# A change to a kernel

A Trainium2 kernel in raw Bass. Each change is traced through the code before it is run; then its result is given, and at the end why.

## The inputs

From the reference program:

~~~python
D_MODEL = 1024
BATCH = 1
SEQ = 256
DEPTH = 2
CHUNK = 64
N_META = 16
ROPE_THETA = 10000.0
EPS = 1e-6
A_HEADS = 4
A_DK = 128
A_DV = 128
A_CONV = 4
B_HEADS = 4
B_DH = 128
IDX_HEADS = 8
IDX_DIM = 64
TOPK_MAX = 256
TOPK_DIV = 4
Q_BLOCK = 64
D_FF = 2816
FFN_CONV = 3
A_WIDTH = A_HEADS * A_DV
B_WIDTH = B_HEADS * B_DH
IN_SPLITS = (A_HEADS * A_DK, A_HEADS * A_DK, A_WIDTH, A_WIDTH, A_HEADS, A_HEADS,
             B_WIDTH, B_DH, B_DH, IDX_HEADS * IDX_DIM, IDX_DIM, IDX_HEADS)
IN_COLS = sum(IN_SPLITS)
SPLIT_POINTS = tuple(int(c) for c in np.cumsum(IN_SPLITS)[:-1])
BLOCK = 128
A_HEADS_2 = 8
A_HEAD_DIM = 64
A_WIDTH_2 = A_HEADS_2 * A_HEAD_DIM
DILATED = ((128, 1), (512, 4), (2048, 16))
B_WIDTH_2 = D_MODEL - A_WIDTH_2
SCONV_WIDTH = 3
IN_SPLITS_2 = (A_WIDTH_2, A_WIDTH_2, A_WIDTH_2, B_WIDTH_2, B_WIDTH_2, B_WIDTH_2)
IN_WIDTH = sum(IN_SPLITS_2)
RET_HEADS = 4
RET_KDIM = D_MODEL // RET_HEADS
RET_VDIM = 2 * D_MODEL // RET_HEADS
RET_CHUNK = 128
def setup_inputs(seed=0):
    out = dict(first_inputs(seed))
    for name, value in second_inputs(seed + 1).items():
        if name != "x":
            out[name + "_2"] = value
    return out
def setup_inputs(seed=0):
    import zlib
    import numpy as np
    out = dict(_drawn_inputs(seed))
    spreads = {}
    factors = {'a_out_norm': 3.113,
     'q_norm': 5.896,
     'k_norm': 7.864,
     'even_q_gain_2': 8.0,
     'even_k_gain_2': 8.0,
     'odd_norm_2': 3.732,
     'ret_gn_gain_2': 7.271,
     'ffn_norm_2': 3.486}
    for name, (base, spread) in spreads.items():
        noise = np.random.default_rng([zlib.crc32(name.encode()), seed]).standard_normal(out[name].shape)
        drawn = base * np.exp(spread * noise) if base else spread * noise
        out[name] = __import__('jax').numpy.asarray(drawn.astype(out[name].dtype))
    for name, factor in factors.items():
        out[name] = (out[name] * factor).astype(out[name].dtype)
    return out
~~~

## The kernel

This version passes the check below. Parts that the changes do not touch are left out, as marked.

~~~python
import math
from contextlib import ExitStack
import numpy as np
import concourse.bass as bass
from concourse import mybir
F32 = mybir.dt.float32
F32R = mybir.dt.float32r
ACT = mybir.ActivationFunctionType
ALU = mybir.AluOpType
AX = mybir.AxisListType.X
ds = bass.ds
P = 128
# ... lines 13 to 15 left out
SEQ = 256
META = 16
T = META + SEQ
# ... lines 19 to 32 left out
KEYS = [at + n for at, n in TB]
UPPER = (4, 5, 6)
SYSTEMS = 4 * (2 * (P // META) + 1)
PANEL = 256
# ... lines 37 to 52 left out
def constants():
    f = np.float32
    p = np.arange(P)
    parts, at = [], {}
    def put(name, a):
        at[name] = sum(x.shape[1] for x in parts)
# ... lines 59 to 104 left out
    return {"arrays": {"c1": first, "c2": second}, "places": (first_at, at, first.shape[1], second.shape[1])}
# ... lines 106 to 119 left out
        self.eng, self.sem, self.base, self.n = eng, sem, 0, 0
# ... lines 121 to 124 left out
    def wait(self, n=None):
# ... lines 126 to 146 left out
)
PLACE.update(plan_aux(JOBS2)[0])
PER = {
# ... lines 150 to 156 stand in the diff
    "gates": 12, "y": 8, "yh": 4, "yl": 4,
    "tap": 2 * 11, "gate_silu": 2 * 11, "ah": 2 * 11, "al": 2 * 11,
    "act_own": 0, "dve_own": 0,
# ... lines 160 to 167 stand in the diff
    ctx = ExitStack()
    consts_at1, consts_at2, n1, n2 = places
    with ctx:
        sem = {name: ctx.enter_context(nc.semaphore(name)) for name in PER if name not in ("panel_in", "lin_read")}
        for name in ("ident_in", "gain_in", "x_in0", "x_in1", "x_in2", "x_in3", "ones_in", "tables_in", "rates_loaded", "zeroed", "blank", "scratch", "gains_in", "gains2_in", "par_in", "stored", "cleared", "pe_stood", "dve_stood", *SECOND):
# ... lines 173 to 177 left out
        lin = [ctx.enter_context(nc.psum_tensor(f"lin{i}", [P, 512], F32)) for i in range(4)]
# ... lines 179 to 181 left out
        def tile(name, shape, at, dt=F32):
            size = 4 * int(np.prod(shape[1:]))
            assert at % 32 == 0 and at + size <= nc.sbuf_usable_end, (name, at + size - nc.sbuf_usable_end)
            return nc.alloc_sbuf_tensor_at(name, shape, dt, offset=at), (at + size + 31) // 32 * 32
# ... lines 186 to 232 left out
        sq_att, _ = tile("sq_att", [P, 5, T], mixer_tail + 8 * DC * T)
        rnq, _ = tile("rnq", [P, 4, T], mt_at)
        rnk, _ = tile("rnk", [P, 4, T], q_at)
        rnb, _ = tile("rnb", [P, 5, T], mixer_tail + 8 * DC * T)
# ... lines 237 to 239 left out
        sq_ik, _ = tile("sq_ik", [P, T], mixer_tail + 8 * DC * T + 4 * 5 * T)
        U, s_at = tile("U", [SYSTEMS, META, META], y_at)
        prod, s_at = tile("prod", [SYSTEMS, 512], s_at)
        part, s_at = tile("part", [SYSTEMS, 64], s_at)
        zero, _ = tile("zero", [P, 4, P], ml_at)
# ... lines 245 to 250 stand in the diff
            return bass.AP(t, 0, [[n, n], [(n + 1) * n, 4], [1, n]])
        def diagonal(t, b):
            n = TB[b][1]
            return bass.AP(t, 0, [[META * n + META, 4 * (n // META)], [n, META], [1, META]])
        def systems(t, b):
            p0 = (64, 0, 32)[b]
            return t[p0:p0 + 4 * (TB[b][1] // META)]
        HALF = P // 2
# ... lines 259 to 265 left out
        rno, _ = tile("rno", [P, 4, T], a_at)
# ... lines 267 to 305 left out
        root_late, o = tile("root_late", [P, T], o)
        root_q, r_at = tile("root_q", [P, T], a_at)
        root_k, r_at = tile("root_k", [P, T], r_at)
# ... lines 309 to 315 left out
        xg, f_at = tile("xg", [P, 2, T], f_at)
# ... lines 317 to 319 left out
        c2, _ = tile("c2", [P, n2], x_at)
# ... lines 321 to 332 left out
        rne, e_at = tile("rne", [P, 8, SEQ], e_at)
        roots_e = sqe[:, 0:2, :].rearrange("p c t -> p (c t)")
# ... lines 335 to 341 left out
        rn4, _ = tile("rn4", [P, 4, SEQ], o_at)
        roots_w = sq16[:, 3, :]
# ... lines 344 to 377 left out
        def at(name, l, n):
            return l * PER[name] + n
# ... lines 380 to 389 left out
        def full(name, l, it=0):
            b, n, step = PLACE[name]
            return aux_full[b], l * AUX_PER[b] + n + it * step
        def read(name, l, it=0, back=0):
# ... lines 394 to 476 left out
                pe.wait_ge(sem["xh"], 4 * g + pair + 1)
# ... lines 478 to 480 left out
                pe.wait_ge(sem["xl"], 4 * g + pair + 1)
# ... lines 482 to 487 left out
            pe.wait_ge(sem["xh"], 4 * g + late + 1)
            product(wH, 1, late)
            product(wL, 1, late)
            pe.wait_ge(sem["xl"], 4 * g + late + 1)
# ... lines 492 to 521 left out
        def _(sp):
# ... lines 523 to 535 left out
            def parameters():
                sp.dma_start(par[:, 0:DEPTH, :], a["gains"][:, 0:DEPTH, :]).then_inc(sem["gains_in"], 16)
                for n, name in enumerate(("dt_bias", "a_log")):
                    sp.dma_start(rates[:, :, 4 * n:4 * n + 4], a[name].unsqueeze(0).to_broadcast([P, DEPTH, 4])).then_inc(sem["rates_loaded"], 16)
            def layer(l):
# ... lines 541 to 560 left out
                def swapped(to, x):
                    for q in range(4):
                        p0, p1 = 32 * q, 32 * (q ^ 1)
                        sp.dma_start(to[p0:p0 + 32], x[p1:p1 + 32]).then_inc(sem["swapped"], 16)
# ... lines 565 to 571 left out
                for b in range(3):
                    n = TB[b][1]
                    sp.dma_start(bass.AP(logits[b], 0, [[n, 4], [1, n]]), iab[NARROW - 4:NARROW, tok(b)]).then_inc(sem["rates_out"], 16)
                sp.wait_ge(sem["rates_out"], at("rates_out", l, 48))
                for b in range(3):
                    sp.dma_start(systems(beta, b), bass.AP(logits[b], 0, [[META, 4 * (TB[b][1] // META)], [1, META]])).then_inc(sem["rates_in"], 16)
# ... lines 578 to 583 left out
                sp.wait_ge(sem["att_unit"], at("att_unit", l, 1))
# ... lines 585 to 662 left out
            def store(c0, n, rnd):
                for c in range(c0, c0 + n):
                    sp.wait_ge(lin_read[c % 4], rnd)
                sp.dma_start(out[:, c0:c0 + n, :], hT[:, c0:c0 + n, META:T]).then_inc(sem["stored"], 16)
# ... lines 667 to 670 left out
            sp.wait_ge(sem["stored"], 4 * 16)
        @block.gpsimd
        def _(pool):
            def squares_added(sq, counter, n0):
                for pair in (1, 2):
                    pool.wait_ge(sem[counter], n0 + pair + 1)
                    if pair == 2:
                        pool.wait_ge(sem["sqs"], next_sum[0])
                    nc.gpsimd.tensor_tensor(sq[:, 0:2, :], sq[:, 0:2, :], sq[:, 2 * pair:2 * pair + 2, :], ALU.add).then_inc(sem["sqs"], 1)
                    next_sum[0] += 1
# ... lines 681 to 690 stand in the diff
                    middle = (early + n1) // 2
                    for q, cols in enumerate((slice(early, middle), slice(middle, n1))):
                        pool.wait_ge(sem["panel_done"], 2 * (q + 1) + 2)
# ... lines 694 to 698 left out
                        for t in (za[b], zx[b]):
                            pool.dma_start(by_token(t, b), zero[:, :, :]).then_inc(sem["scratch"], 16)
                else:
# ... lines 702 to 715 stand in the diff
                cols = slice(q * n2 // 4, (q + 1) * n2 // 4)
# ... lines 717 to 730 stand in the diff
        def _(pe):
            def begin(name, l, it=0):
# ... lines 733 to 745 left out
            def mean_square(name, l, which, ts):
                g, ps = 2 * l + which - 1, begin(name, l)
                pe.wait_ge(sem["sq"], at("sq", l, 4 * (which - 1) + 4))
                pe.wait_ge(sem["sqs"], 3 * g)
# ... lines 750 to 752 left out
            def layer(l):
# ... lines 754 to 781 left out
                multiply(pe, m0 + 5, 0, r0 + 5, [(0, slice(0, NARROW), [(k, nH[:, k, :], nL[:, k, :]) for k in range(DC)])], T, rows_=NARROW)
                pe.wait_ge(sem["sq_heads"], at("sq_heads", l, 2))
# ... lines 784 to 788 left out
                def turned(name, x, p0, n, there):
                    ps = begin(name, l)
                    pe.wait_ge(*there)
                    for b in range(3):
                        t = nc.tensor.transpose(ps[0:TB[b][1], b * n:(b + 1) * n], x[p0:p0 + n, tok(b)], ident[p0:p0 + n, p0:p0 + n])
# ... lines 794 to 797 left out
                pe.wait_ge(sem["sq_ik"], at("sq_ik", l, 1))
                mm(begin("sik", l)[:, 0:T], ones, sq_ik[:, :]).then_inc(filled("sik"), 1)
# ... lines 800 to 815 left out
                def keys_and_queries(b):
                    n = TB[b][1]
                    pe.wait_ge(sem["qk_unit"], at("qk_unit", l, 2))
# ... lines 819 to 876 left out
                pe.wait_ge(sem["sq_att"], at("sq_att", l, 1))
# ... lines 878 to 885 left out
                            pe.wait_ge(sem["silu"], at("silu", l, 3))
# ... lines 887 to 1029 left out
            def multiply_tok(m, s, rnd):
                pe.wait_ge(sem["whi"], 4 * m + 2 * s + 2)
                for j in range(2):
                    pe.wait_ge(lin_read[2 * s + j], rnd)
                    to, rows_ = lin[2 * s + j][:, 0:PANEL], slice(j * P, j * P + P)
# ... lines 1035 to 1047 left out
                pe.wait_ge(sem["sqs"], 3 * (2 * DEPTH + which - 1))
# ... lines 1049 to 1058 left out
                                lambda pair: (sem["nh2"], 4 * (which - 1) + pair + 1), lambda pair: (sem["nl2"], 4 * (which - 1) + pair + 1))
# ... lines 1060 to 1065 left out
                    pe.wait_ge(sem["al2"], FC * (which // 2 - 1) + k0 + n)
# ... lines 1067 to 1081 left out
            pe.wait_ge(sem["nl2"], 4)
# ... lines 1083 to 1094 left out
                pe.wait_ge(sem["epn"], 1 + j)
# ... lines 1096 to 1117 left out
            pe.wait_ge(sem["esq"], 2)
# ... lines 1119 to 1124 left out
            pe.wait_ge(sem["eunit"], 2)
# ... lines 1126 to 1144 left out
            pe.wait_ge(sem["nl2"], 12)
# ... lines 1146 to 1151 left out
            pe.wait_ge(sem["orot"], 4)
            for h in range(4):
                ps = begin(f"os{h}", L)
                for b in range(2):
                    to = ps[:, 0:SEQ] if b == 0 else ps[:, SEQ:SEQ + P]
# ... lines 1157 to 1175 left out
            pe.wait_ge(sem["osum"], 2)
# ... lines 1177 to 1183 left out
            with pe.Fori(0, 2) as i:
                for q in range(2):
                    for s in range(2):
                        pe.wait_ge(sem["og_l"], 2 * s + 2)
# ... lines 1188 to 1192 left out
        def _(act):
# ... lines 1194 to 1203 left out
            def raw_hi(to, ts, g, gains, k, chunk):
# ... lines 1205 to 1207 left out
                ins.then_inc(sem["xh"], 1)
# ... lines 1209 to 1232 left out
            def layer(l):
# ... lines 1234 to 1243 left out
                def w_in(i, to, func=Copy, slots=(0, 1), n=T):
                    for s in slots:
                        split_hi(act, m0 + i + 1, s)
                        act.wait_ge(sem["panel_done"], 2 * (m0 + i) + s + 3)
                        for c in range(2):
                            b = 2 * s + c
                            f(to(b), lin[b][:, 0:n].unsqueeze(1), func).then_inc(lin_read[b], 1)
                def group_silu(g):
                    act.wait_ge(sem["conv"], at("conv", l, 4 * g + 4))
                    qkv = cT[:, 4 * g:4 * g + 4, :]
                    f(qkv, qkv, Silu).then_inc(sem["silu"], 1)
                def group_square(g):
                    act.wait_ge(sem["silu"], at("silu", l, g + 1))
                    f(sqh[:, 4 * g:4 * g + 4, :], cT[:, 4 * g:4 * g + 4, :], Square).then_inc(sem["sq_heads"], 1)
# ... lines 1258 to 1278 left out
                def root_log(names, to, scale, h0=0):
                    for h, name in enumerate(names):
                        act.wait_ge(*full(name, l))
                        f(to[:, h0 + h, :], bank(name)[:, 0:T], Ln, bias=eps_col, scale=scale).then_inc(emptied(name), 1)
# ... lines 1283 to 1292 stand in the diff
                    f(to[:, 1:3, :], bank(name)[:, n:3 * n].rearrange("p (b n) -> p b n", b=2), Copy).then_inc(emptied(name), 1)
# ... lines 1294 to 1299 stand in the diff
                for p0 in (0, IDX_DIM):
                    t = f(ikr[p0:p0 + IDX_DIM, :], lin[0][0:IDX_DIM, 0:T], Copy)
                t.then_inc(lin_read[0], 1)
# ... lines 1303 to 1311 left out
                for b, to in ((3, bvT), (2, bkr)):
                    f(to[:, :], lin[b][:, 0:T], Copy).then_inc(lin_read[b], 1)
# ... lines 1314 to 1321 left out
                def decays(b):
                    n = TB[b][1]
                    act.wait_ge(*full(f"gb{b}", l))
                    act.wait_ge(sem["qk_unit"], at("qk_unit", l, 1))
# ... lines 1326 to 1334 left out
                for b in range(2):
                    f(rawT[:, 16 + b:17 + b, :], lin[b][:, 0:T].unsqueeze(1), Copy).then_inc(lin_read[b], 1)
# ... lines 1337 to 1357 left out
                def inverse_read(name, to):
                    act.wait_ge(*full(name, l))
                    f(to, bank(name)[:, 0:4 * to.shape[2]].rearrange("p (h c) -> p h c", h=4), Copy).then_inc(emptied(name), 1)
                def below(level):
                    for b in (1, 2):
                        inverse_read(f"Y{b}_{level}", Y[b][:, :, 0:HALF])
# ... lines 1364 to 1369 left out
                f(sq_att[:, 0:4, :], rawT[:, 16:20, :], Square)
                f(sq_att[:, 4, :], bkr[:, :], Square).then_inc(sem["sq_att"], 1)
                gate_hi(0, [0])
                index_relu(1)
# ... lines 1374 to 1379 stand in the diff
                for b in range(3):
                    n = TB[b][1]
                    act.wait_ge(*full(f"vt{b}", l))
# ... lines 1383 to 1398 left out
                def softmax(j):
                    n = P if j else META
                    act.wait_ge(sem["nmx"], at("nmx", l, 1 + j))
                    for h in range(4):
                        src, to = (Pm[:, h, 0:KEYS[j]], Pm[:, h, 0:KEYS[j]]) if j else (bank("s0")[0:META, h * META:(h + 1) * META], P0[:, h, :])
                        e = f(to, src, Exp, scale=P ** -0.5, bias=nmx[0:n, j, h:h + 1], accum_out=sm[0:n, j, h:h + 1])
# ... lines 1405 to 1430 left out
                weights_turned(2)
                new_values(2)
                delta_out(2)
# ... lines 1434 to 1439 stand in the diff
                gate_hi(3, [1])
                gate(3)
                with act.Fori(0, 2) as i:
# ... lines 1443 to 1456 left out
                def up(i, first):
# ... lines 1458 to 1461 left out
                    for c in range(2):
                        if first:
                            act.wait_ge(lin_read[c], r + 1)
                        x = xg[:, c, :] if first else lin[c]
                        f(u[:, c, 0:w_us], x[:, w_ts - w_us:w_ts], Copy, scale=parL[:, ds(K_FCONV + 2 * FC + 2 * i + c, 1)]).then_inc(sem["tap"], 1)
                    split_hi(act, m + 1, 1)
                    for c in range(2):
                        act.wait_ge(*((sem["ufirst"], 2 * l + c + 1) if first else (lin_read[c], r + 1)))
                        f(sg[:, c, 0:w_us], u[:, c, 0:w_us], Silu).then_inc(sem["gate_silu"], 1)
                    for c in range(2):
                        act.wait_ge(*((sem["xgs"], 2 * l + c + 1) if first else (lin_read[2 + c], r + 1)))
                        f(aH[:, ds(2 * i + c, 1), 0:w_us], av[:, c, 0:w_us].unsqueeze(1), Copy).then_inc(sem["ah"], 1)
# ... lines 1474 to 1493 left out
            def square2(pair):
                two = ds(2 * pair, 2)
                f(sqf[:, two, :], hT[:, two, META:T], Square).then_inc(sem["sq2"], 1)
            def norm2(which, name, m):
# ... lines 1498 to 1500 left out
                f(rs[:, 0:SEQ], rs[:, 0:SEQ], Exp, scale=-0.5).then_inc(sem["rstd2"], 1)
                split_hi(act, m + 1, 0)
                for pair in range(DC // 2):
                    act.wait_ge(sem["n2"], DC * (which - 1) + 2 * pair + 2)
                    two = slice(2 * pair, 2 * pair + 2)
                    f(nH[:, two, 0:SEQ], nT2[:, two, :], Copy).then_inc(sem["nh2"], 1)
            def take(m, s, to, func=Copy, at_once=False):
# ... lines 1508 to 1510 left out
                for c in range(2):
                    f(to(c), lin[2 * s + c][:, 0:SEQ].unsqueeze(1), func).then_inc(lin_read[2 * s + c], 1)
                if at_once:
                    split_hi(act, m + 1, s)
            def mlp2(j, m, r, last):
# ... lines 1516 to 1519 left out
                def rounded(i):
                    for c in range(2):
                        act.wait_ge(sem["conv2"], j * FC + 2 * i + c + 1)
                        f(aH2[:, ds(2 * i + c, 1), :], av2[:, c, :].unsqueeze(1), Copy).then_inc(sem["ah2"], 1)
                def up(i, first):
                    for s in range(2):
# ... lines 1526 to 1529 left out
                        if s == 0 and not first:
                            act.wait_ge(sem["silu2"], j * FC + 2 * i)
                        for c in range(2):
                            if first:
                                act.wait_ge(lin_read[2 * s + c], r + 1)
                            f(u2[:, 2 * s + c, :], xg2[:, 2 * s + c, :] if first else lin[2 * s + c][:, 0:SEQ], Copy,
                              scale=par[:, DEPTH + j, ds(t2 + s * FC + 2 * i + c, 1)]).then_inc(sem["tap2"], 1)
                        if s == 0 and not first:
                            rounded(i - 1)
                    for c in range(2):
                        act.wait_ge(*((sem["ufirst"], 2 * DEPTH + 4 * j + c + 1) if first else (lin_read[c], r + i + 1)))
                        f(sg2[:, c, :], u2[:, c, :], Silu).then_inc(sem["silu2"], 1)
# ... lines 1542 to 1559 left out
            for i in range(2):
                if i == 0:
                    split_hi(act, M_E + 1, 1)
                for s in range(2) if i else ():
                    take(M_E + i, s, lambda c: raw8[:, 4 * i + 2 * s + c, :].unsqueeze(1))
                for b in range(4):
                    act.wait_ge(lin_read[b], R_E + i + 1)
                f(sqe[:, 4 * i:4 * i + 4, :], raw8[:, 4 * i:4 * i + 4, :], Square).then_inc(sem["esq"], 1)
            take(M_E + 2, 0, lambda c: ght[:, c, :].unsqueeze(1))
            act.wait_ge(*full("eq", L))
# ... lines 1570 to 1575 stand in the diff
                act.wait_ge(sem["enmx"], 1 + j)
                for h in range(8):
                    e = f(x[:, h, :], x[:, h, :], Exp, scale=0.125, bias=nmx8[:, j, h:h + 1])
                e.then_inc(sem["esoft"], 1)
# ... lines 1580 to 1585 left out
            def even_values(j):
                act.wait_ge(*full(f"ev{j}", L))
                f(eH[:, 0:4, j * P:j * P + P], bank(f"ev{j}")[:, :].rearrange("p (c t) -> p c t", c=4), Copy).then_inc(sem["eob_h"], 1)
# ... lines 1589 to 1599 left out
            for s in range(2):
# ... lines 1601 to 1604 left out
                f(eH[:, 4 + 2 * s:6 + 2 * s, :], cvt[:, 2 * s:2 * s + 2, :], Copy).then_inc(sem["eb_h"], 1)
# ... lines 1606 to 1623 left out
            def odd_g(i, s):
                take(M_O + O_G + i, s, lambda c: sgT[:, 4 * i + 2 * s + c, :].unsqueeze(1), Silu)
            def odd_out(h):
                act.wait_ge(sem["ogate"], h + 1)
                f(gH[:, 4 * h:4 * h + 4, :], oR[:, 4 * h:4 * h + 4, :], Copy).then_inc(sem["og_h"], 1)
# ... lines 1629 to 1635 left out
            for h in range(4):
                for e in range(2):
                    act.wait_ge(*read(f"oo{h}{e}", L))
                f(sq16[:, 4 * h:4 * h + 4, :], oR[:, 4 * h:4 * h + 4, :], Square).then_inc(sem["osq"], 1)
            odd_g(0, 1)
            act.preload_act_table_set(EXP_LN)
            act.wait_ge(*full("ow", L))
# ... lines 1643 to 1648 stand in the diff
            odd_out(0)
            odd_g(2, 0)
            odd_out(1)
# ... lines 1652 to 1667 left out
        def _(dve):
# ... lines 1669 to 1671 left out
            def raw_lo(to, hi, ts, g, gains, k, chunk):
                dve.wait_ge(sem["xh"], g)
                for c in range(2):
                    q = ds(chunk + c, 1)
                    ins = v.scalar_tensor_tensor(to[:, q, :], hT[:, q, ts], gains[:, ds(k + chunk + c, 1)], hi[:, q, :].bitcast(F32), ALU.mult, ALU.subtract)
                ins.then_inc(sem["xl"], 1)
# ... lines 1678 to 1700 left out
            def layer(l):
# ... lines 1702 to 1707 left out
                def parameters():
                    own.done(v.tensor_copy(parL[:, 0:2 * P].unsqueeze(1), par[:, ds(l, 1), :]))
                    own.done(v.tensor_copy(parL[:, K_DT:K_DT + 8].unsqueeze(1), rates[:, ds(l, 1), :]))
# ... lines 1711 to 1730 left out
                def convolved(i):
                    for tap in range(4):
                        for c in range(4):
# ... lines 1734 to 1743 left out
                            else:
                                ins.then_inc(sem["conv"], 1)
# ... lines 1746 to 1754 left out
                def times_sin(n, x):
                    dve.wait_ge(sem["swapped"], at("swapped", l, 64 * n + 64))
                    dve.wait_ge(sem["tables_in"], 32)
                    table = const("sin_i", T)[:, T - x.shape[2]:T]
                    v.tensor_tensor(x, x, bf(table, 1, list(x.shape)), ALU.mult).then_inc(sem["rope_sin"], 1)
                def crossed(to, x):
                    for p0, p1 in ((0, 64), (64, 0)):
                        table = const("sin_a", T)[p1:p1 + 64]
                        ins = v.tensor_tensor(to[p0:p0 + 64], x[p1:p1 + 64], bf(table, 1, [64, x.shape[1], T]), ALU.mult)
# ... lines 1764 to 1780 left out
                dve.wait_ge(sem["gt"], at("gt", l, 1))
                for b in range(3):
# ... lines 1783 to 1791 stand in the diff
                    for s in slots:
                        dve.wait_ge(sem["panel_done"], 2 * (m0 + M_GATE + i) + s + 3)
# ... lines 1794 to 1796 left out
                dve.wait_ge(sem["conv"], at("conv", l, 12))
# ... lines 1798 to 1824 left out
                def solved():
# ... lines 1826 to 1831 left out
                    for n in (2, 4, 8):
                        starts = range(0, META, 2 * n)
                        def products(left, right):
                            own.wait()
                            for q, r in enumerate(starts):
                                to = prod[:, q * n ** 3:(q + 1) * n ** 3].rearrange("p (j c i) -> p j c i", j=n, c=n)
                                own.done(v.tensor_tensor(to, bf(left(r), 2, [SYSTEMS, n, n, n]), bf(right(q, r).rearrange("p i c -> p c i"), 1, [SYSTEMS, n, n, n]), ALU.mult))
                        def sums(to, negate):
                            own.wait()
                            for q, r in enumerate(starts):
                                own.done(v.tensor_reduce(to(q, r), prod[:, q * n ** 3:(q + 1) * n ** 3].rearrange("p (j c i) -> p j c i", j=n, c=n), AX, ALU.add, negate=negate))
# ... lines 1843 to 1882 left out
                def joined(level):
                    for b in (1, 2):
                        name, x = f"X{b}_{level}", first_halves(X[b], level)
                        dve.wait_ge(*full(name, l))
                        v.tensor_tensor(x, x, bank(name)[:, 0:4 * HALF].rearrange("p (h g n) -> p h g n", h=4, n=1 << level), ALU.subtract).then_inc(emptied(name), 1)
# ... lines 1888 to 1894 left out
                queries, keys = rawT[:, 16:20, :], bkr[:, :].unsqueeze(1)
# ... lines 1896 to 1901 left out
                dve.wait_ge(sem["rn"], at("rn", l, 1))
                v.scalar_tensor_tensor(ikr[:, :], ikr[:, :], pc(K_IN), rni[:, 0, :], ALU.mult, ALU.mult).then_inc(sem["att_unit"], 1)
# ... lines 1904 to 1913 left out
                times_sin(1, ik_s[:, :].unsqueeze(1))
                added(1, ikr[:, :].unsqueeze(1), ik_s[:, :].unsqueeze(1))
# ... lines 1916 to 1922 left out
                dve.wait_ge(*read("qk2", l))
                masked(4)
                index_scores(1)
# ... lines 1926 to 1932 stand in the diff
                masked(5)
                take_eight(1)
                gate_lo(0, [1])
                split_lo(dve, m0 + M_GATE + 1, 1)
                dve.wait_ge(sem["att_unit"], at("att_unit", l, 3))
                crossed(bk_s[:, :].unsqueeze(1), keys)
                crossed(tmp4[:, :, :], queries)
                added(2, keys, bk_s[:, :].unsqueeze(1))
# ... lines 1941 to 1964 left out
                def inverse_ready(b):
                    dve.wait_ge(*full(f"A{b}", l))
                    x = A[b][0:HALF, :, HALF:P]
                    v.tensor_tensor(x, x, bank(f"A{b}")[0:HALF, 0:4 * HALF].rearrange("p (h c) -> p h c", h=4), ALU.subtract).then_inc(emptied(f"A{b}"), 1)
# ... lines 1969 to 2025 left out
                gated(1)
                gated(2)
# ... lines 2028 to 2034 stand in the diff
                    dve.wait_ge(sem["oa_h"], at("oa_h", l, h + 1))
                    v.tensor_tensor(oL[:, h, :], zT[:, h, :], oH[:, h, :].bitcast(F32), ALU.subtract).then_inc(sem["oa_l"], 1)
# ... lines 2037 to 2042 left out
                with dve.Fori(0, 2) as i:
                    for s in range(2):
# ... lines 2045 to 2047 left out
                        for c in range(2):
                            q = 4 * i + 2 * s + c
                            v.tensor_tensor(yT[:, ds(q, 1), ts], banks[2 + c][:, 0:w_ts].unsqueeze(1), rawT[:, ds(q, 1), ts], ALU.mult).then_inc(free[2 + c], 1)
                            v.tensor_tensor(ytmp[:, c, ts].unsqueeze(1), banks[c][:, 0:w_ts].unsqueeze(1), rawT[:, ds(8 + q, 1), ts], ALU.mult).then_inc(free[c], 1)
                        for c in range(2):
                            q = 4 * i + 2 * s + c
                            dve.wait_ge(*(read(f"br{c}", l, i) if s else (lin_read[c], r0 + R_BRANCH + i + 1)))
                            v.tensor_tensor(yT[:, ds(q, 1), ts], yT[:, ds(q, 1), ts], ytmp[:, c, ts].unsqueeze(1), ALU.add).then_inc(sem["y"], 1)
# ... lines 2056 to 2059 left out
                with dve.Fori(0, 2) as i:
                    for s in range(2):
                        dve.wait_ge(sem["panel_done"], 2 * (m0 + M_OUT + i) + s + 3)
                        for c in range(2):
                            x = hT[:, ds(4 * i + 2 * s + c, 1), ts]
                            v.tensor_tensor(x, x, lin[2 * s + c][:, 0:w_ts].unsqueeze(1), ALU.add).then_inc(lin_read[2 * s + c], 1)
# ... lines 2066 to 2069 left out
                def gate_scaled():
                    dve.wait_ge(sem["panel_done"], 2 * (m0 + M_UP) + 3)
                    for c in range(2):
                        v.tensor_tensor(xg[:, c, 0:w_ts], lin[c][:, 0:w_ts], rs[:, ts], ALU.mult).then_inc(lin_read[c], 1)
# ... lines 2074 to 2078 left out
                def up(i, first):
# ... lines 2080 to 2084 left out
                    for back in (1, 2):
                        for c in range(2):
                            to = max(back - halo, 0)
                            w = parL[:, ds(K_FCONV + (2 - back) * FC + 2 * i + c, 1)]
                            x, acc = (xg[:, c, :] if first else lin[c])[:, to + halo - back:w_ts - back], u[:, c, to:w_us]
# ... lines 2090 to 2092 left out
                            else:
                                own.wait(n0 + c + 1)
                                v.scalar_tensor_tensor(acc, x, w, acc, ALU.mult, ALU.add).then_inc(sem["ufirst"] if first else lin_read[c], 1)
# ... lines 2096 to 2098 left out
                    for c in range(2):
                        dve.wait_ge(sem["gate_silu"], at("gate_silu", l, 2 * i + c + 1))
                        if first:
                            dve.wait_ge(lin_read[2 + c], r + 1)
                            v.tensor_tensor(av[:, c, 0:w_us], av[:, c, 0:w_us], sg[:, c, 0:w_us], ALU.mult).then_inc(sem["xgs"], 1)
# ... lines 2104 to 2106 left out
                    for c in range(2):
                        dve.wait_ge(sem["ah"], at("ah", l, 2 * i + c + 1))
                        q = ds(2 * i + c, 1)
                        v.tensor_tensor(aL[:, q, 0:w_us], av[:, c, 0:w_us].unsqueeze(1), aH[:, q, 0:w_us].bitcast(F32), ALU.subtract).then_inc(sem["al"], 1)
# ... lines 2111 to 2114 left out
                with dve.Fori(0, 2) as i:
                    for p in range(6):
                        m = m0 + M_DOWN + 3 * i + p // 2
                        if p % 3 == 2:
                            dve.wait_ge(sem["panel_done"], 2 * m + p % 2 + 3)
                            for c in range(2):
                                b = 2 * (p // 3) + c
                                x = hT[:, ds(4 * i + b, 1), us]
                                v.tensor_tensor(x, x, lin[b][:, 0:w_us].unsqueeze(1), ALU.add).then_inc(lin_read[b], 1)
# ... lines 2124 to 2138 left out
            def norm2(which, gains, scaled=None):
                dve.wait_ge(sem["rstd2"], which)
                if scaled:
                    scaled(0)
                for c in range(DC):
                    v.scalar_tensor_tensor(nT2[:, c, :], h2[:, c, :], gains(c), rs[:, 0:SEQ], ALU.mult, ALU.mult).then_inc(sem["n2"], 1)
                dve.wait_ge(sem["n2"], DC * which)
                for pair in range(DC // 2):
                    dve.wait_ge(sem["nh2"], 4 * (which - 1) + pair + 1)
                    gs = slice(2 * pair, 2 * pair + 2)
                    v.tensor_tensor(nL[:, gs, 0:SEQ], nT2[:, gs, :], nH[:, gs, 0:SEQ].bitcast(F32), ALU.subtract).then_inc(sem["nl2"], 1)
# ... lines 2150 to 2153 left out
            def add_h(chunk, b):
                x = hT[:, ds(chunk, 1), META:T]
                v.tensor_tensor(x, x, lin[b][:, 0:SEQ].unsqueeze(1), ALU.add).then_inc(lin_read[b], 1)
            def mlp2(j, m, r, last):
# ... lines 2158 to 2164 left out
                def left(i):
                    for c in range(2):
                        dve.wait_ge(sem["ah2"], j * FC + 2 * i + c + 1)
                        q = ds(2 * i + c, 1)
                        v.tensor_tensor(aL2[:, q, :], av2[:, c, :].unsqueeze(1), aH2[:, q, :].bitcast(F32), ALU.subtract).then_inc(sem["al2"], 1)
                def up(i, first):
                    own.base, own.n = L * PER["dve_own"] + i * 4, n0
                    for s in range(2):
                        if first and s == 0:
                            split_lo(dve, m + 1, 0)
                        for c in range(2):
                            q = 2 * s + c
                            w = par[:, DEPTH + j, ds(P + 2 * FC + s * FC + 2 * i + c, 1)]
                            dve.wait_ge(sem["tap2"], j * 2 * FC + 4 * i + q + 1)
                            own.done(v.scalar_tensor_tensor(u2[:, q, 1:SEQ], (xg2[:, q, :] if first else lin[q])[:, 0:SEQ - 1], w, u2[:, q, 1:SEQ], ALU.mult, ALU.add))
                        for c in range(2):
# ... lines 2181 to 2183 left out
                            v.scalar_tensor_tensor(u2[:, q, 2:SEQ], (xg2[:, q, :] if first else lin[q])[:, 0:SEQ - 2], w, u2[:, q, 2:SEQ], ALU.mult, ALU.add).then_inc(sem["ufirst"] if first else lin_read[q], 1)
# ... lines 2185 to 2188 left out
                    for c in range(2):
                        dve.wait_ge(sem["silu2"], j * FC + 2 * i + c + 1)
                        dve.wait_ge(*((sem["ufirst"], 2 * DEPTH + 4 * j + 2 + c + 1) if first else (lin_read[2 + c], r + i + 1)))
                        if not first:
                            dve.wait_ge(sem["al2"], j * FC + 2 * i)
                        v.tensor_tensor(av2[:, c, :], u2[:, 2 + c, :], sg2[:, c, :], ALU.mult).then_inc(sem["conv2"], 1)
# ... lines 2195 to 2227 left out
            def even_greatest(j):
# ... lines 2229 to 2239 left out
                v.tensor_scalar(nmx8[:, j, :], mx8[:, j, :], -0.125, None, ALU.mult).then_inc(sem["enmx"], 1)
            def even_summed(j):
                keys, x = (j + 1) * P, (Pe if j else Pe0)[:, :, :]
                count = c2[:, consts_at2["count"] + j * SEQ:consts_at2["count"] + j * SEQ + keys]
                dve.wait_ge(sem["esoft"], 1 + j)
# ... lines 2245 to 2249 left out
            def even_divided(j):
                x = (Pe if j else Pe0)[:, :, :]
                own.wait()
                v.tensor_tensor(x, x, bf(rsm8[:, j, :], 2, [P, 8, (j + 1) * P]), ALU.mult).then_inc(sem["epn"], 1)
            def even_out_lo(j):
                ts = slice(j * P, j * P + P)
                dve.wait_ge(sem["eob_h"], 1 + j)
# ... lines 2257 to 2267 left out
                    b = 2 * s + c
                    v.tensor_tensor(cvt[:, b, :], lin[b][:, 0:SEQ], cvt[:, b, :], ALU.mult).then_inc(lin_read[b], 1)
# ... lines 2270 to 2276 stand in the diff
            dve.wait_ge(sem["c2_in"], 64)
            even_greatest(0)
# ... lines 2279 to 2302 left out
            for s in range(2):
                if s:
                    times_gate_b(1)
                dve.wait_ge(sem["eb_h"], s + 1)
                v.tensor_tensor(eL[:, 4 + 2 * s:6 + 2 * s, :], cvt[:, 2 * s:2 * s + 2, :], eH[:, 4 + 2 * s:6 + 2 * s, :].bitcast(F32), ALU.subtract).then_inc(sem["eb_l"], 1)
# ... lines 2308 to 2319 left out
            def rotate(n, rnd):
# ... lines 2321 to 2324 left out
                if n:
                    dve.wait_ge(sem["orot"], 2)
# ... lines 2327 to 2332 left out
                v.tensor_tensor(x[0], x[0], tsin[:, 1], ALU.subtract).then_inc(sem["orot"], 1)
                v.tensor_tensor(x[1], x[1], tsin[:, 0], ALU.add).then_inc(sem["orot"], 1)
# ... lines 2335 to 2367 left out
            for two in range(2):
                dve.wait_ge(sem["osq"], 2 * two + 2)
                x = sq16[:, 8 * two:8 * two + 8, :].rearrange("p (h c) t -> p h c t", h=2)
                own.done(v.tensor_tensor(x[:, :, 0:2, :], x[:, :, 0:2, :], x[:, :, 2:4, :], ALU.add))
                own.wait()
# ... lines 2373 to 2379 stand in the diff
            def odd_gate(h):
                own.wait()
                cs = slice(4 * h, 4 * h + 4)
                for b in range(4):
                    dve.wait_ge(lin_read[b], R_O + O_G + h + 1)
                v.tensor_tensor(oR[:, cs, :], oR[:, cs, :], sgT[:, cs, :], ALU.mult).then_inc(sem["ogate"], 1)
            def odd_lo(h):
                cs = slice(4 * h, 4 * h + 4)
                dve.wait_ge(sem["og_h"], h + 1)
                v.tensor_tensor(gL[:, cs, :], oR[:, cs, :], gH[:, cs, :].bitcast(F32), ALU.subtract).then_inc(sem["og_l"], 1)
# ... lines 2390 to 2459 left out
~~~

## The check

Each version is built for the chip and then run in the instruction-level simulator with its race detector on. The run must end, and the outputs must be finite and agree with the reference within bounds. A version can fail by a data race, a semaphore race, a deadlock, NaN or inf, wrong values, a read of memory that it has not written, or a refusal by the build. The simulator fills memory that was never written with NaN and refuses most reads of bytes that still belong to an earlier tile.

## Change 1, to the kernel above

~~~diff
--- before.py
+++ after.py
@@ -150,7 +150,7 @@
     "panel_in": 16 * M_LAYER, "whi": 4 * M_LAYER, "wlo": 4 * M_LAYER, "whi_used": 2 * M_LAYER, "panel_done": 2 * M_LAYER,
     "lin_read": R_LAYER, "ab_in": 16, "iab": 1,
     "sq": DC, "rstd": 2, "n": 2 * DC, "nh": DC, "nl": DC,
-    "conv": 12, "silu": 3, "sq_heads": 2, "sq_att": 1, "sq_ik": 1, "rn": 2, "roots": 4, "roots_q": 4 * 16, "roots_k": 4 * 16, "roots_b": 4 * 16, "roots_o": 4 * 16, "qk_unit": 2, "att_unit": 3,
+    "conv": 12, "silu": 3, "sq_heads": 2, "sq_att": 1, "sq_ik": 1, "rn": 2, "roots": 4, "stored_q": 16, "stored_k": 16, "stored_b": 16, "stored_o": 16, "roots_q": 16, "roots_k": 16, "roots_b": 16, "roots_o": 16, "qk_unit": 2, "att_unit": 3,
     "sp_in": 1, "sp_ln": 1, "gt": 4, "eg": 4, "dec": 3, "kdx": 1, "qe": 1,
     "rates_out": 3 * 16, "rates_in": 3 * 16, "rates_exp": 1, "rope_cos": 4, "rope_sin": 4, "swapped": 2 * 4 * 16, "rope": 4, "score": 6, "ml": 2 * len(UPPER), "mt_out": 3 * 16, "mt_in": 3 * 16, "solved": 1, "bt_out": 2 * 16, "b_out": 3 * 16, "x_back": 2 * 16, "a_back": 3 * 16,
     "nmx": 3, "soft": 2, "pn": 3, "ob_h": 3, "sqo": 3, "oa": 4, "oa_h": 4, "oa_l": 4,
@@ -160,8 +160,8 @@
 }
 PER["act_own"] = 4
 PER["dve_own"] = 158
-SECOND = ("xh", "xl", "sqs", "xg", "xgs", "ufirst", "c2_in", "sq2", "rstd2", "n2", "nh2", "nl2", "raw2", "esq", "eroots", "eroots_in", "eunit", "enmx", "esoft", "epn", "eob_h", "egh", "econv",
-          "eb_h", "eb_l", "oraw", "orot", "osc", "osq", "osum", "oroots", "oroots_in", "ogate", "og_h", "og_l", "tap2", "silu2", "conv2", "ah2", "al2")
+SECOND = ("xh", "xl", "sqs", "xg", "xgs", "ufirst", "c2_in", "sq2", "rstd2", "n2", "nh2", "nl2", "raw2", "esq", "eroots", "erows_out", "eroots_in", "eunit", "enmx", "esoft", "epn", "eob_h", "egh", "econv",
+          "eb_h", "eb_l", "oraw", "orot", "osc", "osq", "osum", "oroots", "orows_out", "oroots_in", "ogate", "og_h", "og_l", "tap2", "silu2", "conv2", "ah2", "al2")
 def bf(ap, axis, shape):
     return ap.unsqueeze(axis).to_broadcast(shape)
 def build(nc, a, places, out):
@@ -245,6 +245,9 @@
         um = [nc.dram_tensor(f"um{b}", (4, TB[b][1] + 1, TB[b][1]), F32) for b in range(3)]
         logits = [nc.dram_tensor(f"logits{b}", (4, TB[b][1]), F32) for b in range(3)]
         za = [nc.dram_tensor(f"za{b}", (4, TB[b][1] + 1, TB[b][1]), F32) for b in range(3)]
+        rows_q, rows_k, rows_b, rows_o = (nc.dram_tensor(f"rows_{x}", (4, T), F32) for x in "qkbo")
+        rows_e = nc.dram_tensor("rows_e", (8, 512), F32)
+        rows_w = nc.dram_tensor("rows_w", (4, SEQ), F32)
         zx = [None] + [nc.dram_tensor(f"zx{b}", (4, P + 1, P), F32) for b in (1, 2)]
         def by_token(t, b):
             n = TB[b][1]
@@ -681,10 +684,9 @@
                 pool.wait_ge(sem["sqs"], next_sum[0])
                 nc.gpsimd.tensor_tensor(sq[:, 0, :], sq[:, 0, :], sq[:, 1, :], ALU.add).then_inc(sem["sqs"], 1)
                 next_sum[0] += 1
-            def heads_out(to, rows_, counter, n, landed):
-                pool.wait_ge(sem[counter], n)
-                for h in range(4):
-                    pool.dma_start(to[:, h, :].unsqueeze(1), rows_[32 * h:32 * h + 1, :].unsqueeze(1).to_broadcast([1, P, to.shape[2]])).then_inc(sem[landed], 16)
+            def spread(to, rows_, stored, landed):
+                pool.wait_ge(*stored)
+                pool.dma_start(to.rearrange("p h t -> p (h t)"), bass.AP(rows_, 0, [[0, P], [1, to.shape[1] * to.shape[2]]])).then_inc(sem[landed], 16)
             next_sum = [0]
             for l in range(DEPTH):
                 if l == 0:
@@ -702,14 +704,14 @@
                     squares_added(sq8[:, :, finished(l - 1)], "sq", at("sq", l, 0))
                 for n, (kind, x) in enumerate((("i", rawT[:, 20:24, META:T]), ("i", ikr[:, :].unsqueeze(1)), ("a", bkr[:, :].unsqueeze(1)), ("a", rawT[:, 16:20, :]))):
                     if n == 1:
-                        heads_out(rnq, root_q, "roots", at("roots", l, 1), "roots_q")
-                        heads_out(rnk, root_k, "roots", at("roots", l, 2), "roots_k")
+                        spread(rnq[:, :, :], rows_q, (sem["stored_q"], at("stored_q", l, 16)), "roots_q")
+                        spread(rnk[:, :, :], rows_k, (sem["stored_k"], at("stored_k", l, 16)), "roots_k")
                     if n == 2:
-                        heads_out(rnb[:, 0:4], root_late, "roots", at("roots", l, 3), "roots_b")
+                        spread(rnb[:, 0:4, :], rows_b, (sem["stored_b"], at("stored_b", l, 16)), "roots_b")
                     pool.wait_ge(*((sem["swapped"], at("swapped", l, 64 * n + 64)) if n < 2 else (sem["rope_sin"], at("rope_sin", l, n + 1))))
                     table = const("cos_" + kind, T)[:, T - x.shape[2]:T]
                     nc.gpsimd.tensor_tensor(x, x, bf(table, 1, list(x.shape)), ALU.mult).then_inc(sem["rope_cos"], 1)
-                heads_out(rno, root_late, "roots", at("roots", l, 4), "roots_o")
+                spread(rno[:, :, :], rows_o, (sem["stored_o"], at("stored_o", l, 16)), "roots_o")
                 squares_added(sq8[:, :, kept(l)], "sq", at("sq", l, 4))
             pool.wait_ge(sem["nl"], DEPTH * PER["nl"])
             for q in range(4):
@@ -717,14 +719,12 @@
                 pool.wait_ge(sem["panel_done"], at("panel_done", DEPTH - 1, 2 * (M_UP + 2 + q) + 2))
                 pool.dma_start(c2[:, cols], a["c2"][:, cols]).then_inc(sem["c2_in"], 16)
             squares_added(sq8[:, :, META:T], "sq", at("sq", DEPTH, 0))
-            pool.wait_ge(sem["eroots"], 1)
-            for c in range(4):
-                for p0 in (0, HALF):
-                    row = 32 * c + p0 // 4
-                    pool.dma_start(rne[p0:p0 + HALF, 2 * c:2 * c + 2, :].rearrange("p c t -> p (c t)").unsqueeze(1), roots_e[row:row + 1, :].unsqueeze(1).to_broadcast([1, HALF, 512])).then_inc(sem["eroots_in"], 16)
+            pool.wait_ge(sem["erows_out"], 32)
+            for n in range(2):
+                pool.dma_start(rne[n * HALF:(n + 1) * HALF, :, :].rearrange("p c t -> p (c t)"), bass.AP(rows_e, 2048 * n, [[0, HALF], [1, 2048]])).then_inc(sem["eroots_in"], 16)
             squares_added(sqf, "sq2", 0)
             squares_added(sqf, "sq2", 4)
-            heads_out(rn4, roots_w, "oroots", 1, "oroots_in")
+            spread(rn4[:, :, :], rows_w, (sem["orows_out"], 16), "oroots_in")
             squares_added(sqf, "sq2", 8)
             pool.wait_ge(sem["c2_in"], 64)
         @block.tensor
@@ -1283,10 +1283,14 @@
                 def root(last, to, bias_, counter="rn"):
                     act.wait_ge(*read(last, l))
                     f(to, to, Exp, scale=-0.5, bias=bias_).then_inc(sem[counter], 1)
+                def rows_stored(to, x, n, counter):
+                    act.wait_ge(sem["roots"], at("roots", l, n))
+                    act.dma_start(bass.AP(to, 0, [[T, 4], [1, T]]), x[0:P:32, :]).then_inc(sem[counter], 16)
                 act.wait_ge(sem["panel_done"], 2 * (m0 + 5) + 3)
                 f(iab[IDX_DIM:NARROW, :], lin[0][IDX_DIM:NARROW, 0:T], Copy).then_inc(sem["iab"], 1)
                 root_log(["ssq"], root_q[:, :].unsqueeze(1), 1.0)
                 root("ssq", root_q[:, :], lnq_col, "roots")
+                rows_stored(rows_q, root_q, 1, "stored_q")
                 def turned(name, to, n):
                     act.wait_ge(*full(name, l))
                     own.done(f(to[0:META, 0, :], bank(name)[0:META, 0:n], Copy))
@@ -1294,6 +1298,7 @@
                 turned("ta", ab, 16)
                 root_log(["ssk"], root_k[:, :].unsqueeze(1), 1.0)
                 root("ssk", root_k[:, :], 0.0, "roots")
+                rows_stored(rows_k, root_k, 2, "stored_k")
                 for p0 in (0, IDX_DIM):
                     t = f(sq_ik[p0:p0 + IDX_DIM, :], lin[0][0:IDX_DIM, 0:T], Square)
                 t.then_inc(sem["sq_ik"], 1)
@@ -1374,6 +1379,7 @@
                 gate_hi(0, [1])
                 root_log(["sbq"], root_late[:, :].unsqueeze(1), 1.0 / P)
                 root("sbq", root_late[:, :], 0.0, "roots")
+                rows_stored(rows_b, root_late, 3, "stored_b")
                 root_log(["sbk"], rnb, 1.0 / P, 4)
                 root("sbk", rnb[:, 4, :], 0.0)
                 below(4)
@@ -1434,6 +1440,7 @@
                 weighted_values(2)
                 root_log(["so"], root_late[:, :].unsqueeze(1), 1.0 / P)
                 root("so", root_late[:, :], 0.0, "roots")
+                rows_stored(rows_o, root_late, 4, "stored_o")
                 for h in range(4):
                     act.wait_ge(sem["oa"], at("oa", l, h + 1))
                     f(oH[:, h, :], zT[:, h, :], Copy).then_inc(sem["oa_h"], 1)
@@ -1570,6 +1577,9 @@
             f(roots_e, bank("eq")[:, :], Ln, bias=eps_col, scale=1.0 / 64).then_inc(emptied("eq"), 1)
             act.wait_ge(*read("eq", L))
             f(roots_e, roots_e, Exp, scale=-0.5).then_inc(sem["eroots"], 1)
+            act.wait_ge(sem["eroots"], 1)
+            for n in range(2):
+                act.dma_start(bass.AP(rows_e, 2048 * n, [[512, 4], [1, 512]]), roots_e[16 * n:P:32, :]).then_inc(sem["erows_out"], 16)
             take(M_E + 2, 1, lambda c: ght[:, 2 + c, :].unsqueeze(1))
             def even_exp(j):
                 x = Pe if j else Pe0
@@ -1643,6 +1653,8 @@
             f(roots_w, bank("ow")[:, 0:SEQ], Ln, bias=eps_col, scale=1.0 / 512).then_inc(emptied("ow"), 1)
             act.wait_ge(*read("ow", L))
             f(roots_w, roots_w, Exp, scale=-0.5).then_inc(sem["oroots"], 1)
+            act.wait_ge(sem["oroots"], 1)
+            act.dma_start(bass.AP(rows_w, 0, [[SEQ, 4], [1, SEQ]]), roots_w[0:P:32, :]).then_inc(sem["orows_out"], 16)
             act.preload_act_table_set(SILU)
             odd_g(1, 0)
             odd_g(1, 1)
@@ -1783,9 +1795,9 @@
                     n = TB[b][1]
                     v.tensor_tensor(gtri[b], bf(const("upto", n, n), 1, [n, 4, n]), bf(gg[0:n, b, :], 2, [n, 4, n]), ALU.mult).then_inc(sem["gt"], 1)
                 split_lo(dve, m0 + 6, 0)
-                dve.wait_ge(sem["roots_q"], at("roots_q", l, 64))
+                dve.wait_ge(sem["roots_q"], at("roots_q", l, 16))
                 v.tensor_tensor(cT[:, 0:4, :], cT[:, 0:4, :], rnq[:, :, :], ALU.mult).then_inc(sem["qk_unit"], 1)
-                dve.wait_ge(sem["roots_k"], at("roots_k", l, 64))
+                dve.wait_ge(sem["roots_k"], at("roots_k", l, 16))
                 v.tensor_tensor(cT[:, 4:8, :], cT[:, 4:8, :], rnk[:, :, :], ALU.mult).then_inc(sem["qk_unit"], 1)
                 own.wait()
                 def gate_lo(i, slots=(0, 1)):
@@ -1926,7 +1938,7 @@
                 keys_decayed()
                 dve.wait_ge(sem["rn"], at("rn", l, 2))
                 v.scalar_tensor_tensor(bkr[:, :], bkr[:, :], pc(K_KN), rnb[:, 4, :], ALU.mult, ALU.mult).then_inc(sem["att_unit"], 1)
-                dve.wait_ge(sem["roots_b"], at("roots_b", l, 64))
+                dve.wait_ge(sem["roots_b"], at("roots_b", l, 16))
                 v.scalar_tensor_tensor(rawT[:, 16:20, :], rawT[:, 16:20, :], pc(K_QN), rnb[:, 0:4, :], ALU.mult, ALU.mult).then_inc(sem["att_unit"], 1)
                 joined(4)
                 split_lo(dve, m0 + M_GATE + 1, 0)
@@ -2028,7 +2040,7 @@
                 out_lo(2)
                 split_lo(dve, m0 + M_GATE + 3, 1)
                 own.wait()
-                dve.wait_ge(sem["roots_o"], at("roots_o", l, 64))
+                dve.wait_ge(sem["roots_o"], at("roots_o", l, 16))
                 for h in range(4):
                     v.tensor_tensor(zT[:, h, :], zT[:, h, :], rno[:, h, :], ALU.mult).then_inc(sem["oa"], 1)
                 for h in range(4):
@@ -2270,7 +2282,7 @@
             split_lo(dve, M_E + 3, 0)
             for n, gain in ((0, KE_QG), (1, KE_KG)):
                 x = raw8[:, 4 * n:4 * n + 4, :]
-                dve.wait_ge(sem["eroots_in"], 8 * 16)
+                dve.wait_ge(sem["eroots_in"], 32)
                 v.scalar_tensor_tensor(x, x, p2(0, gain), rne[:, 4 * n:4 * n + 4, :], ALU.mult, ALU.mult).then_inc(sem["eunit"], 1)
             split_lo(dve, M_E + 3, 1)
             times_gate_c(0)
@@ -2373,7 +2385,7 @@
                 v.tensor_tensor(x[:, :, 0, :], x[:, :, 0, :], x[:, :, 1, :], ALU.add).then_inc(sem["osum"], 1)
             split_lo(dve, M_O + O_G + 1, 1)
             def odd_normed(h):
-                dve.wait_ge(sem["oroots_in"], 4 * 16)
+                dve.wait_ge(sem["oroots_in"], 16)
                 for e in range(4):
                     c = 4 * h + e
                     own.done(v.scalar_tensor_tensor(oR[:, c, :], oR[:, c, :], p2(1, KO_GN + c), rn4[:, h, :], ALU.mult, ALU.mult))
~~~

### Trace

1. The diff in order.
 - `PER`: `stored_q/k/b/o` are added at 16 each, and `roots_q/k/b/o` go from 4*16 to 16.
 - `SECOND`: `erows_out` and `orows_out` are added.
 - DRAM: `rows_q/k/b/o` (4, T), `rows_e` (8, 512) and `rows_w` (4, SEQ) are new.
 - Pool: `heads_out` becomes `spread`, with one DMA per table out of DRAM. The eight DMAs of the even mixer become two, and `rn4` is filled by `spread`.
 - ACT: `rows_stored` is called after four `root` calls. Two stores of `roots_e` and one of `roots_w` are added.
 - DVE: the `roots_*`, `eroots_in` and `oroots_in` thresholds change.

2. Semaphore names and totals. The `stored_*` names get semaphores from `for name in PER`, and the two `SECOND` names from `*SECOND`. The names printed in `PER` and `SECOND` number below the 256 on the core, of which some are reserved, and six more are added. Per layer `spread` issues one DMA, +16. With T=272 and DEPTH=2, DVE's `at("roots_q", l, 16)` is 0*16+16=16, then 1*16+16=32, which equals the totals after layers 0 and 1. `stored_q` gives 16 and 32 in the same way. `eroots_in` gets two DMAs, 32, and the wait is 32. `oroots_in` gets one, and the wait is 16. `erows_out` gets two and the wait is 32. Every wait asks for the full sum, so no partial completion meets it.

3. Is `rows_stored` issued before the root exists? `root` ends `f(to, to, Exp, ...).then_inc(sem[counter], 1)` with counter `"roots"`. The store first does `act.wait_ge(sem["roots"], at("roots", l, n))`, n=1,2,3,4 in issue order. Values are 1..4 in layer 0 and 5..8 in layer 1, and `"roots"` has PER 4. The intermediate `root("sbk", rnb[:, 4, :], 0.0)` uses the default `"rn"`, so it does not disturb the count. The DMA starts after the Exp has completed.

4. Which partitions travel? Formerly row `32 * h` went to `to[:, h, :]`. Now `x[0:P:32, :]` takes partitions 0, 32, 64, 96, each T=272 columns, into DRAM AP `[[T, 4], [1, T]]`: row h at 272h. `spread` reads `[[0, P], [1, 4*272]]`, 1088 elements, into `to` flattened. Element 272h+t lands in `to[:, h, t]`. `rnb[:, 0:4, :]` of a 5-row tile is contiguous over its first 1088 elements, so the flatten is legal. Values agree for h=0, 1 and 3.

5. Is a partition step of 32 legal? The Trainium skill's SBUF page restricts compute engines to a step of one row. These are DMAs, and the DMA page's warning is about later dims that step partitions. Here the partitions are in dim 0 and the later dim is a contiguous run, so the mis-addressing it describes does not arise. A repeated DMA source is permitted by the same page, and each destination element is named once.

6. Even mixer. Old: c in 0..3, p0 in (0, 64), row 32c + p0//4, so 32c or 32c+16, into `rne[p0:p0+64, 2c:2c+2]`. New store n: `roots_e[16 * n:P:32, :]` gives rows 16n, 16n+32, 16n+64, 16n+96, i.e. 32c+16n for c=0..3. Offset 2048n + 512c. The last slice for n=1 is 16,48,80,112, four rows, matching `[[512, 4], [1, 512]]`. Pool reads 2048 elements from 2048n into partitions 64n..64n+63, eight chunks of 256; chunk pair c is 512c..512c+511. First (n=0,c=0) is row 0, middle (n=0,c=2) is row 64, last (n=1,c=3) is row 112. All match, and the final element 4095 is inside 8*512=4096.

7. Odd mixer. `roots_w[0:P:32, :]` is 4 rows of 256 into `[[SEQ, 4], [1, SEQ]]`, and `rn4` takes 1024 elements. ACT waits `oroots` 1 first, and pool waits `(sem["orows_out"], 16)`. Nothing in the DRAM is read before it lands.

8. Can a source row be overwritten while its store reads it? `root_late` is stored for `b`, then rewritten by the Ln of `so`. Store completes → `stored_b` → pool spread → `roots_b` → DVE's query scaling, `att_unit` 3 → scores and softmax, where ACT waits `nmx` → later `so`. The layer-1 `sbq` rewrite follows ACT's wait on `oa`, which follows `roots_o`. `root_q` and `root_k` share `a_at` with `rno`. The `rno` spread waits `stored_o`, issued long after `stored_q` and `stored_k` were consumed by pool itself. The source reads now end before the spread rather than with it, so reuse guarded by `roots_*` stays guarded.

9. Can layer 1 overwrite a DRAM row that layer 0's spread still reads? `rows_q`: the spread completes `roots_q`, DVE increments `qk_unit`, and ACT waits `qk_unit` in `decays`, before layer 1's store. `rows_k`: DVE's second `qk_unit` precedes PE's `keys_and_queries`, whose results feed the layer. `rows_b`: through `att_unit` 3 as in step 8. `rows_o`: DVE waits `roots_o`, then `oa`, then ACT waits `oa`. All are ordered, and `rows_e` and `rows_w` are used once.

10. Do the destinations lose a wait? `heads_out` waited on `roots`. `spread` waits on a store that ACT issued after its own `roots` wait, so the old ordering is implied. For `rnb` over `sq_att`, ACT passed `full("sbq")` first, which follows PE's reading of queries. `rnq`, `rnk`, `rne` and `rn4` inherit the same preconditions.

11. A cycle? Directly before each store ACT waits for its own increment. Pool then waits for the stores, and they need nothing from pool. Pool's call positions are unchanged, including `squares_added(sqf, "sq2", 8)` after the `rn4` spread. `act.preload_act_table_set(SILU)` after the store touches no data row.

12. Engine legality. The new DMAs are fp32 to fp32 with no cast. ACT may issue HWDGE and pool SWDGE by the DMA page. No operand is in PSUM, and descriptor counts are tiny. SBUF growth is zero.

13. Weighing. The riskiest new access is pool's read of `rows_b`, with the reuse of `root_late`. It closes by `pool.wait_ge(*stored)` and by DVE's wait on `roots_b` at 16 per layer. Some consumers are unprinted, so the printed lines do not show every link of these chains. The forecast is a version that ends with the same values.

Verdict before the run: it passes the check (chance of passing: 88 in 100).

### Result

The version passed the check. It also gave the right result on a Trainium2 chip.

## Why change 1 passed

A near version failed with a semaphore race:

~~~text
SemaphoreRace: Pool (I-1715) waits for semaphore $118 rows_out >= 16, which can be met by Activation (I-10782) (incremented it to 16) and also by Activation (I-10791) (incremented it to 32): on hardware the wait may pass after either.
~~~

From that version to this one:

~~~diff
--- before.py
+++ after.py
@@ -151,5 +151,5 @@
     "lin_read": R_LAYER, "ab_in": 16, "iab": 1,
     "sq": DC, "rstd": 2, "n": 2 * DC, "nh": DC, "nl": DC,
-    "conv": 12, "silu": 3, "sq_heads": 2, "sq_att": 1, "sq_ik": 1, "rn": 2, "roots": 4, "rows_out": 4 * 16, "roots_q": 16, "roots_k": 16, "roots_b": 16, "roots_o": 16, "qk_unit": 2, "att_unit": 3,
+    "conv": 12, "silu": 3, "sq_heads": 2, "sq_att": 1, "sq_ik": 1, "rn": 2, "roots": 4, "stored_q": 16, "stored_k": 16, "stored_b": 16, "stored_o": 16, "roots_q": 16, "roots_k": 16, "roots_b": 16, "roots_o": 16, "qk_unit": 2, "att_unit": 3,
     "sp_in": 1, "sp_ln": 1, "gt": 4, "eg": 4, "dec": 3, "kdx": 1, "qe": 1,
     "rates_out": 3 * 16, "rates_in": 3 * 16, "rates_exp": 1, "rope_cos": 4, "rope_sin": 4, "swapped": 2 * 4 * 16, "rope": 4, "score": 6, "ml": 2 * len(UPPER), "mt_out": 3 * 16, "mt_in": 3 * 16, "solved": 1, "bt_out": 2 * 16, "b_out": 3 * 16, "x_back": 2 * 16, "a_back": 3 * 16,
@@ -705,12 +705,12 @@
                 for n, (kind, x) in enumerate((("i", rawT[:, 20:24, META:T]), ("i", ikr[:, :].unsqueeze(1)), ("a", bkr[:, :].unsqueeze(1)), ("a", rawT[:, 16:20, :]))):
                     if n == 1:
-                        spread(rnq[:, :, :], rows_q, (sem["rows_out"], at("rows_out", l, 16)), "roots_q")
-                        spread(rnk[:, :, :], rows_k, (sem["rows_out"], at("rows_out", l, 32)), "roots_k")
+                        spread(rnq[:, :, :], rows_q, (sem["stored_q"], at("stored_q", l, 16)), "roots_q")
+                        spread(rnk[:, :, :], rows_k, (sem["stored_k"], at("stored_k", l, 16)), "roots_k")
                     if n == 2:
-                        spread(rnb[:, 0:4, :], rows_b, (sem["rows_out"], at("rows_out", l, 48)), "roots_b")
+                        spread(rnb[:, 0:4, :], rows_b, (sem["stored_b"], at("stored_b", l, 16)), "roots_b")
                     pool.wait_ge(*((sem["swapped"], at("swapped", l, 64 * n + 64)) if n < 2 else (sem["rope_sin"], at("rope_sin", l, n + 1))))
                     table = const("cos_" + kind, T)[:, T - x.shape[2]:T]
                     nc.gpsimd.tensor_tensor(x, x, bf(table, 1, list(x.shape)), ALU.mult).then_inc(sem["rope_cos"], 1)
-                spread(rno[:, :, :], rows_o, (sem["rows_out"], at("rows_out", l, 64)), "roots_o")
+                spread(rno[:, :, :], rows_o, (sem["stored_o"], at("stored_o", l, 16)), "roots_o")
                 squares_added(sq8[:, :, kept(l)], "sq", at("sq", l, 4))
             pool.wait_ge(sem["nl"], DEPTH * PER["nl"])
@@ -720,6 +720,6 @@
                 pool.dma_start(c2[:, cols], a["c2"][:, cols]).then_inc(sem["c2_in"], 16)
             squares_added(sq8[:, :, META:T], "sq", at("sq", DEPTH, 0))
+            pool.wait_ge(sem["erows_out"], 32)
             for n in range(2):
-                pool.wait_ge(sem["erows_out"], 16 * n + 16)
                 pool.dma_start(rne[n * HALF:(n + 1) * HALF, :, :].rearrange("p c t -> p (c t)"), bass.AP(rows_e, 2048 * n, [[0, HALF], [1, 2048]])).then_inc(sem["eroots_in"], 16)
             squares_added(sqf, "sq2", 0)
@@ -1284,12 +1284,12 @@
                     act.wait_ge(*read(last, l))
                     f(to, to, Exp, scale=-0.5, bias=bias_).then_inc(sem[counter], 1)
-                def rows_stored(to, x, n):
+                def rows_stored(to, x, n, counter):
                     act.wait_ge(sem["roots"], at("roots", l, n))
-                    act.dma_start(bass.AP(to, 0, [[T, 4], [1, T]]), x[0:P:32, :]).then_inc(sem["rows_out"], 16)
+                    act.dma_start(bass.AP(to, 0, [[T, 4], [1, T]]), x[0:P:32, :]).then_inc(sem[counter], 16)
                 act.wait_ge(sem["panel_done"], 2 * (m0 + 5) + 3)
                 f(iab[IDX_DIM:NARROW, :], lin[0][IDX_DIM:NARROW, 0:T], Copy).then_inc(sem["iab"], 1)
                 root_log(["ssq"], root_q[:, :].unsqueeze(1), 1.0)
                 root("ssq", root_q[:, :], lnq_col, "roots")
-                rows_stored(rows_q, root_q, 1)
+                rows_stored(rows_q, root_q, 1, "stored_q")
                 def turned(name, to, n):
                     act.wait_ge(*full(name, l))
@@ -1299,5 +1299,5 @@
                 root_log(["ssk"], root_k[:, :].unsqueeze(1), 1.0)
                 root("ssk", root_k[:, :], 0.0, "roots")
-                rows_stored(rows_k, root_k, 2)
+                rows_stored(rows_k, root_k, 2, "stored_k")
                 for p0 in (0, IDX_DIM):
                     t = f(sq_ik[p0:p0 + IDX_DIM, :], lin[0][0:IDX_DIM, 0:T], Square)
@@ -1380,5 +1380,5 @@
                 root_log(["sbq"], root_late[:, :].unsqueeze(1), 1.0 / P)
                 root("sbq", root_late[:, :], 0.0, "roots")
-                rows_stored(rows_b, root_late, 3)
+                rows_stored(rows_b, root_late, 3, "stored_b")
                 root_log(["sbk"], rnb, 1.0 / P, 4)
                 root("sbk", rnb[:, 4, :], 0.0)
@@ -1441,5 +1441,5 @@
                 root_log(["so"], root_late[:, :].unsqueeze(1), 1.0 / P)
                 root("so", root_late[:, :], 0.0, "roots")
-                rows_stored(rows_o, root_late, 4)
+                rows_stored(rows_o, root_late, 4, "stored_o")
                 for h in range(4):
                     act.wait_ge(sem["oa"], at("oa", l, h + 1))
~~~

The place most easily broken is the handover from ACT's stores to pool's spreads through DRAM. Each store now increments its own semaphore, and pool waits for that one: `spread(rnq[:, :, :], rows_q, (sem["stored_q"], at("stored_q", l, 16)), "roots_q")`. In layer 0 only the `rows_q` store can bring `stored_q` to 16. Layer 1's store follows on a chain through `roots_q` and `qk_unit`.

The near version put all four stores on `rows_out`. Its message shows pool waiting for `rows_out >= 16` while two Activation increments, to 16 and to 32, could both meet it; they are likely the `rows_q` and `rows_k` stores of layer 0. Between them ACT waits for PSUM results and for its own `roots`, not for the first store to land. The Trainium skill's DMA page gives the chip's rule: a DMA's engines finish independently, and with two DMAs in flight on one semaphore a wait can pass before the first has fully landed. Pool could then read `rows_q` too early.

`erows_out` still serves two stores in flight together, but pool waits once for `erows_out` at 32, the full sum, which no single store can supply. The near version waited for `16 * n + 16`; its run stopped at `rows_out` first, so a failure there is likely but not run.

The trace in hindsight. Step 2 decided it with "Every wait asks for the full sum, so no partial completion meets it", together with the separate `stored_*` names; step 9 adds the order across layers. Recounted: 16 then 32 per `stored_*`, 32 for `erows_out`, 16 for `orows_out`, 1088 elements per spread of `rows_q`, `rows_k`, `rows_b` and `rows_o`, last even element 4095. Step 11 is false where it says that the stores "need nothing from pool": ACT reaches the `rows_o` store only after the softmax, which by step 8's own chain needs pool's spread into `rnb`. There is still no cycle, because that spread stands earlier in pool's order than the wait for `stored_o`. Steps 8, 9 and 10 lean on left-out lines for the softmax, the gating and PE's `sbq` squares; the pass supports those orders. Step 5 reasoned that a partition step of 32 in dim 0 of a DMA is legal; the build and the chip result settle it.

To carry over. When one DMA is split into a store and a reload through DRAM, check that each reload's wait is on a semaphore only its own store can raise to that value, or asks for the sum of all stores that share it, or that each increment the wait does not count is ordered after the wait or after the increments it counts.
